# A change to a kernel

A Trainium2 kernel in Tile. Each change is traced through the code before it is run; then its result is given, and at the end why.

## The inputs

From the reference program:

~~~python
D_MODEL = 1024
BATCH = 1
SEQ = 2048
DEPTH = 1
CHUNK = 64
N_MEM = 256
D_MIX = D_MODEL
D_RNN = D_MIX // 2
D_ATT = D_MIX - D_RNN
N_RNN_BLOCKS = 8
RNN_BLOCK = D_RNN // N_RNN_BLOCKS
CONV_WIDTH = 4
RG_LRU_C = 8.0
N_ATT_HEADS = 8
ATT_HEAD_DIM = D_ATT // N_ATT_HEADS
LEFT_CHUNKS = 8
BAND = (LEFT_CHUNKS + 1) * CHUNK
REL_CLIP = 128
N_XHEADS = 4
XHEAD_DIM = D_MODEL // N_XHEADS
N_GROUPS = 4
EXPERTS_PER_GROUP = 8
N_EXPERTS = N_GROUPS * EXPERTS_PER_GROUP
TOP_K = 2
D_EXPERT = D_MODEL // 2
MOE_BLOCK = 128
D_IN_PROJ = 2 * D_RNN + 3 * D_ATT
EPS = 1e-6
NEG_INF = -1e30
kernel_name = 'hymba_style_streaming_hybrid_block'
~~~

The reference program's inputs, by name, type and shape:

~~~text
x: float32 [1, 2048, 1024]
mem: float32 [1, 256, 1024]
ln1_w: float32 [1, 1024]
w_in: float32 [1, 1024, 2560]
conv_w: float32 [1, 4, 512]
conv_b: float32 [1, 512]
rnn_wa: float32 [1, 8, 64, 64]
rnn_ba: float32 [1, 512]
rnn_wx: float32 [1, 8, 64, 64]
rnn_bx: float32 [1, 512]
rnn_lambda: float32 [1, 512]
rel_bias: float32 [1, 8, 257]
gn_rnn_w: float32 [1, 512]
gn_att_w: float32 [1, 512]
w_out: float32 [1, 1024, 1024]
ln2_w: float32 [1, 1024]
mem_norm_w: float32 [1024]
xq_w: float32 [1, 1024, 1024]
xk_w: float32 [1, 1024, 1024]
xv_w: float32 [1, 1024, 1024]
xo_w: float32 [1, 1024, 1024]
ln3_w: float32 [1, 1024]
router_group_w: float32 [1, 1024, 4]
router_group_b: float32 [1, 4]
router_expert_w: float32 [1, 4, 1024, 8]
router_expert_b: float32 [1, 4, 8]
expert_gate_w: float32 [1, 32, 1024, 512]
expert_up_w: float32 [1, 32, 1024, 512]
expert_down_w: float32 [1, 32, 512, 1024]
final_norm_w: float32 [1024]
~~~

## The kernel

This version passes the check below. Parts that the changes do not touch are left out, as marked.

~~~python
from contextlib import ExitStack
import numpy as np
import concourse.bass as bass
import concourse.tile as tile
from concourse import mybir
from concourse.bass import ds, MemoryType
from concourse.masks import make_identity
F32 = mybir.dt.float32
F32R = mybir.dt.float32r
BF16 = mybir.dt.bfloat16
I32 = mybir.dt.int32
U32 = mybir.dt.uint32
# ... lines 13 to 15 left out
ET = mybir.EngineType
PSUM = MemoryType.PSUM
DRAM = MemoryType.DRAM
P = 128
S = 2048
D = 1024
KC = D // P
TB = 512
NTB = S // TB
NT = S // P
# ... lines 26 to 28 left out
NE = 32
DE = 512
CAP = 2560
# ... lines 32 to 35 left out
PV = dict(ln1=(0, 8), ln2=(8, 8), memw=(16, 8), gn=(24, 8), convw=(32, 16), convb=(48, 4),
          ba=(52, 4), bx=(56, 4), lam=(60, 4), ln3=(64, 8))
NPV = 72
def f32(ap):
    return ap.bitcast(F32)
class K:
    def __init__(self, tc, a, out, dbg=None):
        self.tc, self.nc, self.a, self.out, self.dbg = tc, tc.nc, a, out, dbg or {}
    def mm3(self, ps, lh, ll, rh, rl, start, stop):
        mm = self.nc.tensor.matmul
        mm(ps, lh, rh, start=start, stop=False)
        mm(ps, lh, rl, start=False, stop=False)
        mm(ps, ll, rh, start=False, stop=stop)
# ... lines 49 to 57 left out
    def consts(self, cp, dp):
# ... lines 59 to 74 left out
        self.h3_d = dp.tile([S + P, D], F32, name="h3_d")
        self.acc_d = dp.tile([S + P, D], F32, name="acc_d")
        self.tab_d = dp.tile([NE * CAP, 2], I32, name="tab_d")
        self.lst_d = dp.tile([1, 2 * 64], I32, name="lst_d")
    def col(self, name, i):
        o, _ = PV[name]
# ... lines 81 to 94 left out
    def split_w(self, raw, shape, eng="mix", pool=None, lo=None):
        nc = self.nc
        wt = (pool or self.pw).tile([P, 2] + shape, F32R, name="w_hl", tag="w")
# ... lines 98 to 124 left out
    def make_h(self, t, rbs):
        nc, a = self.nc, self.a
        for k in range(KC):
            xt = self.pt2.tile([P, TB], F32, name="xt", tag="t2")
# ... lines 129 to 135 left out
    def memory_side(self, pm, between):
# ... lines 137 to 140 left out
        def load(nm, m):
            w = self.php.tile([P, KC, P], F32, name="wkv", tag="t4")
            nc.sync.dma_start(out=w, in_=a[nm][m])
            return w
        raw = []
# ... lines 146 to 151 left out
        rows = []
# ... lines 153 to 173 left out
        for nm in ("xk", "xv"):
# ... lines 175 to 177 left out
            for m in range(KC):
                if nm == "xk" and m == 0:
                    raw.pop(0)
                    wt = wt0
                else:
                    w = raw.pop(0) if raw else load(nm, m)
                    wt = [self.split_w(w[:, 4 * q:4 * q + 4], [4, P], pool=self.pmw) for q in range(2)]
# ... lines 185 to 199 left out
    def fold(self, kv):
# ... lines 201 to 204 left out
        def load():
            for nm in ("xqT", "xo"):
                for h in range(4):
                    raw = []
                    for k in range(2):
                        w = self.php.tile([P, D], F32, name="wqo", tag="t4")
                        nc.sync.dma_start(out=w, in_=a[nm][h, :, k])
                        raw.append(w)
                    for n in range(2):
                        yield [self.split_w(w[:, n * TB:(n + 1) * TB], [TB], pool=self.pmw, lo=eng)
                               for w, eng in zip(raw, (nc.vector, nc.gpsimd))]
# ... lines 216 to 222 left out
        nxt = [next(loads)]
# ... lines 224 to 285 left out
    def load_w(self, c, g):
        nc = self.nc
        wt = self.pw.tile([P, 2, KC, P], F32R, name="w_hl", tag="w")
        for q in range(2):
            ks = slice(4 * q, 4 * q + 4)
            w = self.pt2.tile([P, 4, P], F32, name="w_raw", tag="t2")
# ... lines 292 to 313 left out
    def step(self, c, t, st, wts, gh, gl, fill, h):
# ... lines 315 to 318 left out
        def run(g):
            r = None
            for r in self.proj(wts[g], h):
                fill(cnt[0])
                cnt[0] += 1
            return r
# ... lines 325 to 345 left out
        for gi in range(2):
            pg = self.psM.tile([P, TB], F32, name="pg", tag="m")
# ... lines 348 to 397 left out
    def attention(self, c, t, st, bias):
# ... lines 399 to 404 left out
        live = {}
# ... lines 406 to 418 left out
        def scores(hd, j):
# ... lines 420 to 433 left out
            nm = self.sm.tile([P, 1], F32, name="nm")
            nc.vector.tensor_scalar_mul(nm, mx, -1.0)
            ls = self.sm.tile([P, 1], F32, name="ls")
            nc.scalar.activation(pr[:, 0:n], pr[:, 0:n], AF.Exp, bias=nm, accum_out=ls)
# ... lines 438 to 441 left out
        def transp(hd, j):
            pr = live.pop((hd, j))
            if j % 2 == 0:
                live["P", hd, j // 2] = self.r2.tile([P, 2, 10, P], F32R, name="PT")
# ... lines 446 to 452 left out
            src = ptp[:, 0:n].rearrange("p (b q) -> p b q", q=P)
            nc.scalar.copy(PT[:, 0, s0:s0 + nb], src)
            nc.vector.tensor_sub(PT[:, 1, s0:s0 + nb], src, f32(PT[:, 0, s0:s0 + nb]))
        def out(hd, pr):
# ... lines 457 to 459 left out
            todo = []
            for u in (4, 3, 2, 1, 0, 5):
# ... lines 462 to 465 left out
                for l in range(2):
                    if u == 0:
                        todo.append((pav[:, 0], lh, PT[:, l, 0]))
                    elif u == 5:
                        todo.append((pav[:, 1], lh, PT[:, l, 9]))
                    else:
                        todo.append((pav, lh, PT[:, l, u:u + 5:4]))
            for ii, (o, lh, rh) in enumerate(todo):
                nc.tensor.matmul(o, lh, rh, start=(ii == 0), stop=(ii == len(todo) - 1))
            own = slice(64 * hd, 64 * hd + 64)
            oth = slice(64 - 64 * hd, 128 - 64 * hd)
            tmp = self.r2.tile([P, 2, P], F32, name="avt")
            nc.scalar.copy(tmp[own], pav[oth])
            nc.vector.tensor_add(ya[own, 2 * pr * P:(2 * pr + 2) * P].rearrange("p (b q) -> p b q", q=P), pav[own], tmp[own])
        def done():
            nc.gpsimd.dma_start(out=self.yT[t][:, 4 + c], in_=ya)
            self.acc_sq(1, t, c, ya)
        units = [(hd, j) for hd in range(2) for j in range(4)]
        slots = [[] for _ in range(13)]
        for i, (hd, j) in enumerate(units):
            slots[i].append(lambda hd=hd, j=j: scores(hd, j))
            slots[i + 3].append(lambda hd=hd, j=j: transp(hd, j))
            if j % 2 == 1:
                slots[i + 5].append(lambda hd=hd, j=j: out(hd, j // 2))
        slots[0].append(vprep)
        slots[12].append(done)
        return slots
    def acc_sq(self, grp, t, c, y):
        nc = self.nc
        d = self.q2_d[grp][t]
        sq = self.pt2.tile([P, TB], F32, name="sq", tag="t2")
        nc.gpsimd.tensor_tensor(sq, y, y, op=ALU.mult)
        if c > 0:
            pq = self.pt2.tile([P, TB], F32, name="sqp", tag="t2")
            nc.sync.dma_start(out=pq, in_=d)
            nc.gpsimd.tensor_tensor(sq, sq, pq, op=ALU.add)
        nc.gpsimd.dma_start(out=d, in_=sq)
    def wout_load(self, k):
        nc = self.nc
        w = self.php.tile([P, D], F32, name="wo_raw", tag="t4")
        nc.sync.dma_start(out=w, in_=self.a["w_out"][:, k])
        if k < 5:
            wt = self.pw.tile([P, 2, D], F32R, name="w_hl", tag="w")
            nc.scalar.copy(wt[:, 0], w)
            nc.gpsimd.tensor_tensor(wt[:, 1], w, f32(wt[:, 0]), op=ALU.subtract)
            self.wo.append((wt[:, 0], wt[:, 1]))
        else:
            th = self.php.tile([P, D], F32R, name="wo_h", tag="t4")
            tl = self.php.tile([P, D], F32R, name="wo_l", tag="t4")
            nc.scalar.copy(th, w)
            nc.vector.tensor_sub(tl, w, f32(th))
            self.wo.append((th, tl))
    def mix_load(self, ht):
        nc = self.nc
        t, hf = divmod(ht, 2)
        cs = slice(256 * hf, 256 * hf + 256)
        q = self.pt2.tile([P, 2, 256], F32, name="q2l", tag="t2")
        ys = []
        for grp in range(2):
            nc.sync.dma_start(out=q[:, grp], in_=self.q2_d[grp][t][:, cs])
            yt = self.php.tile([P, 4, 256], F32, name="yt", tag="t4")
            nc.sync.dma_start(out=yt, in_=self.yT[t][:, 4 * grp:4 * grp + 4, cs])
            ys.append(yt)
# ... lines 529 to 532 left out
        return ys, self.rstd(self.sm, pss, 512, 4, "r1")
    def mix(self, ld):
        nc = self.nc
        ys, r = ld
# ... lines 537 to 541 left out
        for g in range(KC):
            y = ys[g // 4][:, g % 4]
            nc.vector.scalar_tensor_tensor(y, y, self.col("gn", g), rv[:, g // 4], op0=ALU.mult, op1=ALU.mult)
            m = self.pt2.tile([P, 2, 256], F32R, name="mix", tag="t2")
            nc.scalar.copy(m[:, 0], y)
            nc.vector.tensor_sub(m[:, 1], y, f32(m[:, 0]))
            out.append(m)
        return out
    def out_tile(self, it, mx, fill=None):
        nc = self.nc
        i = it % 2
        xr = self.php.tile([P, D], F32, name="xrow", tag="t4")
        nc.sync.dma_start(out=xr, in_=self.a["x"][it * P:(it + 1) * P])
        tok = slice(i * P, (i + 1) * P)
        ss = self.sm.tile([P, 2], F32, name="ss1")
        for n in range(2):
            cs = slice(n * TB, (n + 1) * TB)
            if fill is None:
# ... lines 560 to 562 left out
            o = pool.tile([P, TB], F32, name="po", tag=tag)
            for k in range(KC):
                self.mm3(o, mx[k][:, 0, tok], mx[k][:, 1, tok], self.wo[k][0][:, cs], self.wo[k][1][:, cs],
                         k == 0, k == KC - 1)
                if fill is not None and k % 4 == 3:
                    fill()
            nc.vector.tensor_add(xr[:, cs], xr[:, cs], o)
            ins = nc.scalar.activation(o, xr[:, cs], AF.Square, accum_out=ss[:, n:n + 1])
# ... lines 571 to 573 left out
    def front(self, ctx2, after_attention):
        nc, tc, a = self.nc, self.tc, self.a
        with ExitStack() as ctx:
            E = ctx.enter_context
            self.sm = E(tc.tile_pool(name="f_sm", bufs=4))
            self.pt2 = E(tc.tile_pool(name="f_t2", bufs=21))
            self.php = E(tc.tile_pool(name="f_t4", bufs=12))
            self.pw = E(tc.tile_pool(name="f_w", bufs=5))
            self.psA = E(tc.tile_pool(name="f_psA", bufs=2, space=PSUM))
            self.psM = E(tc.tile_pool(name="f_psM", bufs=2, space=PSUM))
# ... lines 584 to 589 left out
            self.pmw = mem.enter_context(tc.tile_pool(name="f_memw", bufs=7, side="right"))
            self.psF = mem.enter_context(tc.tile_pool(name="f_psF", bufs=4, space=PSUM))
            wts, pre, mk = [], [], None
            def between(m):
# ... lines 594 to 596 left out
                elif m > 3:
                    pre.append(next(mk))
            kv = self.memory_side(pm, between)
            fold = self.fold(kv)
            slots = [[] for _ in range(20)]
            def first(i):
                for _ in range(6):
                    next(fold, None)
                if i == 5:
                    for _ in fold:
                        pass
                    mem.close()
                    self.psS = E(tc.tile_pool(name="f_psS", bufs=1, space=PSUM))
                    self.psT = E(tc.tile_pool(name="f_psT", bufs=1, space=PSUM))
                    self.r2 = R("r_2", 2)
                    self.r3 = R("r_3", 3)
                    self.r4 = R("r_4", 4)
            slots[:6] = [[lambda i=i: first(i)] for i in range(6)]
# ... lines 615 to 625 left out
            for c in range(NC4):
# ... lines 627 to 630 left out
                for t in range(NTB):
                    h = self.load_h(t) if c else pre + list(mk)
                    if c == 0 and t + 1 < NTB:
# ... lines 634 to 636 left out
                        for i in range(6, 10):
                            slots[i].append(lambda: pre.append(next(mk)))
                    if (c, t) == (1, 1):
                        slots[6].append(self.table_init)
                    if t == 0 and c:
                        slots[2].append(lambda c=c, w=wts: w.append(self.load_w(c, 4)))
                    if t == NTB - 1:
                        for k in range(4):
                            slots[2 + 2 * k].append((lambda k=k: nxt_w.append(self.load_w(c + 1, k))) if c + 1 < NC4
                                                    else (lambda k=k: self.wout_load(k)))
                        slots[5].append((lambda: nxt_g.append(gates(c + 1))) if c + 1 < NC4
                                        else (lambda: lds.append(self.mix_load(0))))
# ... lines 649 to 651 left out
                    self.step(c, t, st, wts, gts[0], gts[1], fill, h)
                    if t == 0:
                        for hd in range(2):
                            bt = self.r2.tile([P, 640], F32, name="bias")
                            nc.sync.dma_start(out=bt, in_=a["band"][2 * c + hd])
                            bias.append(bt)
                    new = self.attention(c, t, st, bias)
                    late = slots[10:]
                    slots = new + [[] for _ in range(10)]
                    for i, l in enumerate(late):
# ... lines 662 to 667 left out
            def fill2():
                if flat:
                    for f in flat.pop(0):
                        f()
            mx = self.mix(lds.pop(0))
# ... lines 673 to 675 left out
            for ht in range(8):
                if ht + 1 < 8:
                    lds.append(self.mix_load(ht + 1))
                for i in range(2):
                    it = 2 * ht + i
                    ins = self.out_tile(it, mx, fill2 if it < 4 else None)
                    if i == 0 and ht + 1 < 8:
                        nxt = self.mix(lds.pop(0))
                    if it == 3:
                        while flat:
# ... lines 686 to 688 left out
                    if it > 3:
                        with tc.issue_after(ins.ins if hasattr(ins, "ins") else ins):
                            next(load_A, None)
                mx = nxt
            for _ in load_A:
                pass
    def route_consts(self, cp):
# ... lines 696 to 700 left out
        nc.gpsimd.iota(self.rowbase, pattern=[[CAP, NE]], base=0, channel_multiplier=0,
# ... lines 702 to 711 left out
        self.run = cp.tile([P, NE], BF16, name="run")
        nc.vector.memset(self.run, 0.0)
# ... lines 714 to 719 left out
    def phase2(self):
        nc, tc, a = self.nc, self.tc, self.a
        with ExitStack() as ctx:
            p1 = ctx.enter_context(tc.tile_pool(name="p2_1", bufs=1, reuse_waits="tile"))
            p2 = ctx.enter_context(tc.tile_pool(name="p2_2", bufs=2, reuse_waits="tile"))
            p4 = ctx.enter_context(tc.tile_pool(name="p2_4", bufs=15, reuse_waits="tile"))
# ... lines 726 to 731 left out
            def load_VO():
                for k in range(KC):
                    vt = p1.tile([P, 2, D], F32R, name=f"vo{k}")
                    nc.sync.dma_start(out=f32(vt[:, 1]), in_=self.VO_d[:, k])
                    VO.append(vt)
            ln3 = p1.tile([P, D], F32, name="ln3")
            nc.sync.dma_start(out=ln3, in_=a["ln3"])
            rs2 = self.rstd(p1, self.ss2, D, NT, "rs2")
            T4 = lambda name, shape, dt=F32: p4.tile([P] + shape, dt, name=name, tag="t4")
            def transp_split(src, hi, lo, qs=(0, 1)):
                for q in qs:
                    pt = psT.tile([P, 4, P], F32, name="pt")
                    for k in range(4):
                        nc.tensor.transpose(pt[:, k], src[:, (4 * q + k) * P:(4 * q + k + 1) * P], self.ident)
                    nc.scalar.copy(hi[:, 4 * q:4 * q + 4], pt)
                    if lo is not None:
# ... lines 748 to 759 left out
            def stage_s(i, s, n):
                xh, xl = s["xT"]
                r = rs2[:, i:i + 1]
                if n == 0:
                    s["pr"] = T4("pr", [4, NMEM])
                    for nm in ("mx", "nm", "ls", "rl"):
                        s[nm] = p2.tile([P, 4], F32, name=nm, tag=nm)
                sc = psC.tile([P, 2, NMEM], F32, name="sc")
                pr = s["pr"]
                mx, nm, ls, rl = (s[n_] for n_ in ("mx", "nm", "ls", "rl"))
                hs = slice(2 * n, 2 * n + 2)
                for k in range(KC):
                    self.mm3(sc, xh[:, k], xl[:, k], At[k][:, 0, hs], At[k][:, 1, hs], k == 0, k == KC - 1)
                nc.vector.tensor_reduce(mx[:, hs], sc, axis=AX.X, op=ALU.max)
                nc.vector.tensor_scalar(nm[:, hs], mx[:, hs], r, -1.0, op0=ALU.mult, op1=ALU.mult)
                for h in range(2 * n, 2 * n + 2):
                    nc.scalar.activation(pr[:, h], sc[:, h % 2], AF.Exp, scale=r, bias=nm[:, h:h + 1],
# ... lines 777 to 785 left out
            def stage_v(i, s):
# ... lines 787 to 790 left out
                for n in range(2):
                    cs = slice(n * TB, (n + 1) * TB)
                    po = psP.tile([P, TB], F32, name="po")
                    for k in range(KC):
                        self.mm3(po, qh[:, k], ql[:, k], VO[k][:, 0, cs], VO[k][:, 1, cs], k == 0, k == KC - 1)
                    nc.vector.tensor_add(x2[:, cs], x1[:, cs], po)
                    nc.scalar.activation(x1[:, cs], x2[:, cs], AF.Square, accum_out=ss[:, n:n + 1])
                    s["x2"] = x2
                    if n == 0:
                        yield
                rows = slice(i * P, (i + 1) * P)
                nc.gpsimd.dma_start(out=self.acc_d[rows], in_=x2)
# ... lines 803 to 805 left out
                if i == NT - 1:
                    yield
                h3 = T4("h3", [D])
                nc.vector.scalar_tensor_tensor(h3, x2, r3, ln3, op0=ALU.mult, op1=ALU.mult)
                (nc.sync if i == NT - 1 else nc.gpsimd).dma_start(out=self.h3_d[rows], in_=h3)
                yield
            def stage_rt(i, s, qs=(0, 1)):
                if 0 in qs:
                    s["xt"] = T4("xt", [KC, P])
                transp_split(s["x2"], s["xt"], None, qs)
            def stage_rl(i, s):
                xt = s["xt"]
                pl = ps1.tile([P, 36], F32, name="pl", tag="ps1")
                for k in range(KC):
                    nc.tensor.matmul(pl, xt[:, k], self.wr[:, k], start=(k == 0), stop=(k == KC - 1))
                self.route(p2, ps1, i, pl, s["r3"])
            S_ = [{} for _ in range(NT + 1)]
# ... lines 823 to 827 left out
            for i in range(NT - 1):
# ... lines 829 to 841 left out
                if i + 2 < NT:
                    stage_t(i + 2, S_[i + 2])
                v = stage_v(i, S_[i])
                next(v)
                if i == NT - 2:
                    stage_p(i + 1, S_[i + 1])
                next(v)
            stage_rt(NT - 2, S_[NT - 2])
            v = stage_v(NT - 1, S_[NT - 1])
            next(v)
            stage_rl(NT - 2, S_[NT - 2])
            self.rstd(p2, self.ss2[:, 0:1], D, 1, "r3")
            stage_rt(NT - 1, S_[NT - 1], (0,))
            next(v)
            stage_rt(NT - 1, S_[NT - 1], (1,))
            stage_rl(NT - 1, S_[NT - 1])
            next(v)
    def route(self, p2, ps1, i, pl, r3):
# ... lines 860 to 862 left out
        nc.vector.scalar_tensor_tensor(lg[:, 0:4], pl[:, 0:4], r3, self.rb36[:, 0:4], op0=ALU.mult, op1=ALU.add)
        nc.vector.scalar_tensor_tensor(lg[:, 8:40], pl[:, 4:36], r3, self.rb36[:, 4:36], op0=ALU.mult, op1=ALU.add)
# ... lines 865 to 870 left out
        ge = p2.tile([P, 4], F32, name="ge")
        gs = p2.tile([P, 1], F32, name="gs")
        nc.scalar.activation(ge, lg[:, 0:4], AF.Exp, bias=ngm, accum_out=gs)
# ... lines 874 to 880 left out
        nc.vector.tensor_tensor(lgm, lg[:, 8:40].rearrange("p (g e) -> p g e", g=4),
                                pen.unsqueeze(2).to_broadcast([P, 4, 8]), op=ALU.add)
# ... lines 883 to 889 left out
        wt = p2.tile([P, 4], F32, name="wt")
        nm1 = p2.tile([P, 1], F32, name="nm1")
        nc.vector.tensor_scalar_mul(nm1, e8[:, 0:1], -1.0)
        nc.scalar.activation(wt[:, 2:3], e8[:, 1:2], AF.Exp, bias=nm1)
        nc.vector.tensor_scalar_add(wt[:, 3:4], wt[:, 2:3], 1.0)
        rw = p2.tile([P, 1], F32, name="rw")
        nc.vector.reciprocal(rw, wt[:, 3:4])
        nc.vector.tensor_mul(wt[:, 0:1], rw, gp)
        nc.vector.tensor_mul(wt[:, 1:2], wt[:, 0:1], wt[:, 2:3])
# ... lines 899 to 905 left out
        nc.tensor.matmul(pp, self.ones_b, self.run, start=False, stop=True)
        nc.vector.tensor_add(self.run, self.run, ms)
# ... lines 908 to 918 left out
        nc.vector.tensor_copy(pair[:, :, 1].bitcast(F32), wt[:, 0:2])
        st = [nc.gpsimd.indirect_dma_start(
            out=self.tab_d, out_offset=bass.IndirectOffsetOnAxis(ap=dsti[:, k:k + 1], axis=0),
            in_=pair[:, k], in_offset=None) for k in range(2)]
        self.tc.declare_no_dep(st[1].ins, st[0].ins, reason="a place in the lists each")
    def slots(self, cp):
        nc, tc = self.nc, self.tc
        with tc.tile_pool(name="sl", bufs=1, side="right") as p, tc.tile_pool(name="sl_ps", bufs=1, space=PSUM, side="right") as ps:
            pc = ps.tile([P, NE], F32, name="pc")
            nc.tensor.matmul(pc, self.ones_b, self.run, start=True, stop=True)
            pcc = ps.tile([NE, 1], F32, name="pcc")
            nc.tensor.matmul(pcc, self.run, self.ones_b[:, 0:1], start=True, stop=True)
# ... lines 931 to 941 left out
            pe = ps.tile([1, NE], F32, name="pe")
            nc.tensor.matmul(pe, self.iotap[0:NE], R, start=True, stop=True)
            self.es = cp.tile([1, NE], I32, name="es")
            nc.vector.tensor_copy(self.es, pe)
    def overflow(self, p, pt, st):
        nc = self.nc
        b1 = p.tile([NE, 1], F32, name="b1")
        nc.vector.tensor_scalar(b1, self.rank, 3.0, 64.0, op0=ALU.is_lt, op1=ALU.mult)
        b2 = p.tile([NE, 1], F32, name="b2")
        nc.vector.tensor_scalar(b2, self.rank, 16.0, 64.0, op0=ALU.is_lt, op1=ALU.mult)
        base = p.tile([NE, 1], F32, name="base")
        nc.vector.tensor_scalar(base, b1, b2, 128.0, op0=ALU.add, op1=ALU.add)
        j16 = p.tile([NE, 16], F32, name="j16")
        nc.vector.tensor_scalar(j16, self.iota32[0:NE, 0:16], 128.0, base, op0=ALU.mult, op1=ALU.add)
        f2 = p.tile([NE, 16], F32, name="f2")
        nc.vector.tensor_scalar(f2, j16, self.cnt, None, op0=ALU.is_lt)
        inc = p.tile([NE, 16], F32, name="inc")
        nc.vector.tensor_tensor_scan(inc, self.ones[0:NE, 0:16], f2, 0.0, op0=ALU.mult, op1=ALU.add)
        totb = p.tile([NE, 1], BF16, name="totb")
        nc.vector.tensor_copy(totb, inc[:, 15:16])
        po = pt[0:NE, 0:1]
        nc.tensor.matmul(po, self.tri[0:NE, 0:NE], totb, start=True, stop=True)
        pn = pt[0:1, 1:2]
        nc.tensor.matmul(pn, totb, self.ones_b[0:NE, 0:1], start=True, stop=True)
        self.n_over = p.tile([1, 2], I32, name="n_over")
        nc.vector.tensor_copy(self.n_over[:, 0:1], pn)
        nc.vector.tensor_scalar_min(self.n_over[:, 1:2], pn, 1.0)
        off = p.tile([NE, 1], F32, name="off")
        nc.vector.tensor_copy(off, po)
        od = p.tile([NE, 16], F32, name="od")
        nc.vector.scalar_tensor_tensor(od, inc, off, f2, op0=ALU.add, op1=ALU.mult)
        i64 = p.tile([NE, 64], F32, name="i64")
        nc.gpsimd.iota(i64, pattern=[[1, 64]], base=1, channel_multiplier=0, allow_small_or_imprecise_dtypes=True)
        val = p.tile([NE, 16], F32, name="val")
        nc.vector.tensor_scalar_mul(val, j16, 1.0 / 64)
        ecap = p.tile([NE, 1], F32, name="ecap")
        nc.vector.tensor_scalar_mul(ecap, self.iotap[0:NE], float(CAP // 64))
        nc.vector.tensor_scalar(val, val, ecap, None, op0=ALU.add)
        pl = pt[0:1, 128:256].rearrange("p (a b) -> p a b", a=2)
        sel = st[0:NE].rearrange("p (a b) -> p a b", a=16)
        for j in range(16):
            nc.vector.tensor_scalar(sel[:, j], i64, od[:, j:j + 1], None, op0=ALU.is_equal)
        for j in range(16):
            nc.tensor.matmul(pl[:, 0], val[:, j:j + 1], sel[:, j], start=(j == 0), stop=(j == 15))
        for j in range(16):
            nc.tensor.matmul(pl[:, 1], self.iotap[0:NE], sel[:, j], start=(j == 0), stop=(j == 15))
        li = p.tile([1, 2, 64], I32, name="li")
        nc.vector.tensor_copy(li, pl)
        nc.sync.dma_start(out=self.lst_d, in_=li.rearrange("p a b -> p (a b)"))
    def moe(self):
# ... lines 992 to 1001 stand in the diff
            p3f = pool("m_f", 1)
            psX = pool("m_psX", 1, space=PSUM)
            psG = pool("m_psG", 3, space=PSUM)
# ... lines 1005 to 1053 stand in the diff
                xv = b.xs[0:n].rearrange("p (k r) -> p k r", r=KC)
                for k in range(KC):
                    nc.tensor.transpose(px[:, k], xv[:, :, k], self.ident[0:n, 0:n])
                if n == P:
                    xh = p3.tile([P, KC, P], F32R, name="xh")
                    xl = p3.tile([P, KC, P], F32R, name="xl")
                    b.x = [(xh, 0), (xh, 1), (xl, 0)]
                else:
                    xr = pxr.tile([P, KC, P], F32R, name="xr")
                    xh, xl = xr[:, :, 0:n], xr[:, :, n:2 * n]
# ... lines 1064 to 1081 stand in the diff
                n = b.n
                lo = T2("lo", [P, DE])
                nc.scalar.copy(lo[0:n], pg[n:2 * n])
                nc.vector.tensor_add(lo[0:n], lo[0:n], pg[0:n])
                return lo
            def act(b, pg):
                n = b.n
                g = whole(b, pg, "g")
                th = T2("th", [P, DE])
                nc.scalar.activation(th[0:n], g[0:n], AF.Tanh, scale=0.5)
                nc.vector.scalar_tensor_tensor(th[0:n], th[0:n], 1.0, g[0:n], op0=ALU.add, op1=ALU.mult)
                b.sg = th
            def hmid(b, pu):
                n = b.n
                u = whole(b, pu, "u")
                nc.vector.scalar_tensor_tensor(b.sg[0:n], b.sg[0:n], b.wh[0:n], u[0:n], op0=ALU.mult, op1=ALU.mult)
            def htrans(b):
                n = b.n
                ph = psH.tile([P, 4, n], F32, name="ph", tag="ph")
                hv = b.sg[0:n].rearrange("p (k r) -> p k r", r=4)
                for k in range(4):
                    nc.tensor.transpose(ph[:, k], hv[:, :, k], self.ident[0:n, 0:n])
                if n == P:
                    hth = T2("hth", [P, 4, P], F32R)
                    htl = T2("htl", [P, 4, P], F32R)
                    b.h = [(hth, 0), (hth, 1), (htl, 0)]
                else:
                    ht = T2("ht", [P, 4, P], F32R)
                    hth, htl = ht[:, :, 0:n], ht[:, :, n:2 * n]
                    b.h = [(ht, 0), (ht, 1)]
                nc.scalar.copy(hth, ph)
                nc.vector.tensor_sub(htl, ph, f32(hth))
            def add_rows(b, ys, op=ALU.add):
# ... lines 1115 to 1147 stand in the diff
                ss = pti.tile([P, 1], F32, name="fss")
                nc.scalar.activation(f32(junk)[0:n].rearrange("p a b -> p (a b)"), src[0:n], AF.Square, accum_out=ss[0:n])
                r = self.rstd(pti, ss, D, 1, "fr")
                nc.vector.scalar_tensor_tensor(dst[0:n], src[0:n], r[0:n], fw[0:n], op0=ALU.mult, op1=ALU.mult)
            def out_rows(b, src):
                return nc.gpsimd.indirect_dma_start(out=self.out[0], in_=src[0:b.n], in_offset=None,
                                             out_offset=bass.IndirectOffsetOnAxis(ap=b.ti[0:b.n, 0:1], axis=0),
                                             bounds_check=S - 1, oob_is_err=False)
            def acc_rows(b, dst):
                nc.gpsimd.indirect_dma_start(out=dst[0:b.n], out_offset=None, in_=self.acc_d,
# ... lines 1158 to 1192 stand in the diff
                    nc.vector.tensor_add(b.rows[0:b.n], b.rows[0:b.n], ys[0:b.n])
                    norm(b.new, b.rows, b.n)
                def end(l):
                    for _ in l.step:
# ... lines 1197 to 1230 stand in the diff
                def step(n):
# ... lines 1232 to 1286 stand in the diff
                n = nc.values_load(self.n_over[0:1, 0:1], min_val=0, max_val=64)
                def listed(i, name, bound):
                    v = pti.tile([1, 1], I32, name="ue")
                    nc.sync.dma_start(out=v, in_=self.lst_d[:, ds(i, 1)])
                    return nc.values_load(v[0:1, 0:1], engines=[ET.SP], min_val=0, max_val=bound)
                with tc.For_i(0, n, 1) as i:
# ... lines 1293 to 1311 stand in the diff
    def dump(self, name, tiles):
        if name in self.dbg:
            for i, t in enumerate(tiles):
                self.nc.sync.dma_start(out=self.dbg[name][i], in_=t)
    def build(self, stop=9):
        tc = self.tc
        with ExitStack() as ctx:
            cp = ctx.enter_context(tc.tile_pool(name="const", bufs=1))
            dp = ctx.enter_context(tc.tile_pool(name="scr", bufs=1, space=DRAM))
            self.consts(cp, dp)
            self.rnn_consts(cp)
            self.route_consts(cp)
            with ExitStack() as c2:
                def load_A():
# ... lines 1326 to 1328 left out
                    for i, t in enumerate(self.x1_pre):
                        self.nc.sync.dma_start(out=t, in_=self.x1_d[i])
                    for k in range(KC):
                        t = pa.tile([P, 2, 4, NMEM], F32R, name=f"At{k}")
                        self.nc.scalar.dma_start(out=f32(t[:, 1]), in_=self.A_d[:, k])
                        self.At.append(t)
                        yield
# ... lines 1336 to 1343 left out
                self.dump("x2", [self.acc_d])
                self.dump("h3", [self.h3_d])
# ... lines 1346 to 1349 left out
def prep(inp):
# ... lines 1351 to 1354 left out
    o["xT"] = x.T.reshape(KC, P, NTB, TB).transpose(2, 1, 0, 3)
# ... lines 1356 to 1365 left out
    for gi, s in enumerate(("rnn_wa", "rnn_wx")):
# ... lines 1367 to 1372 left out
    def put(name, arr):
        st, n = PV[name]
        pv[:, st:st + n] = arr.reshape(n, P).T
    put("ln1", f("ln1_w")[0])
    put("ln2", f("ln2_w")[0])
    put("memw", f("mem_norm_w"))
    put("gn", np.concatenate([f("gn_rnn_w")[0], f("gn_att_w")[0]]))
    put("convw", f("conv_w")[0].reshape(4, 4, P).transpose(1, 0, 2))
    put("convb", f("conv_b")[0])
    put("ba", f("rnn_ba")[0])
    put("bx", f("rnn_bx")[0])
    put("lam", f("rnn_lambda")[0])
    put("ln3", f("ln3_w")[0])
# ... lines 1386 to 1391 left out
    o["wr"] = np.concatenate([f("router_group_w")[0], f("router_expert_w")[0].transpose(1, 0, 2).reshape(D, NE)],
                             axis=1).reshape(KC, P, 36).transpose(1, 0, 2)
# ... lines 1394 to 1396 left out
    o["gate"] = f("expert_gate_w")[0]
    o["up"] = f("expert_up_w")[0]
    o["down"] = f("expert_down_w")[0]
    return {k: np.ascontiguousarray(v, dtype=np.float32) for k, v in o.items()}
def kernel(**inputs):
# ... lines 1402 to 1405 left out
    for name, arr in prep(inputs).items():
        arrays[f"in_{name}_dram"] = arr
        aps[name] = nc.dram_tensor(f"in_{name}_dram", arr.shape, F32, kind="ExternalInput").ap()
# ... lines 1409 to 1413 left out
~~~

## The check

Each version is built for the chip and then run in the instruction-level simulator with its race detector on. The run must end, and the outputs must be finite and agree with the reference within bounds. A version can fail by a data race, a semaphore race, a deadlock, NaN or inf, wrong values, a read of memory that it has not written, or a refusal by the build. The simulator fills memory that was never written with NaN and refuses most reads of bytes that still belong to an earlier tile. Tile gives a tile its slot at its first write; tiles of one tag take their slots in the order in which the code first writes them, while other ready work may be reordered; a deadlock over slots is found when the kernel is built.

## Change 1, to the kernel above

~~~diff
--- before.py
+++ after.py
@@ -992,10 +992,11 @@
         nc, tc, a = self.nc, self.tc, self.a
         with ExitStack() as ctx:
             pool = lambda name, bufs, **kw: ctx.enter_context(tc.tile_pool(name=name, bufs=bufs, reuse_waits="tile", **kw))
-            praw = pool("m_raw", 3)
-            pw = pool("m_w", 7)
-            pti = pool("m_ti", 5)
-            p4 = pool("m_4", 3)
+            praw = pool("m_raw", 7)
+            pw = pool("m_w", 13)
+            pti = pool("m_ti", 8)
+            pxs = pool("m_xs", 2)
+            pys = pool("m_ys", 2)
             p2 = pool("m_2", 8)
             pxr = pool("m_xr", 2)
             p3 = pool("m_3", 3)
@@ -1005,49 +1006,59 @@
             psH = pool("m_psH", 1, space=PSUM)
             psY = pool("m_psY", 2, space=PSUM)
             T2 = lambda name, shape, dt=F32: p2.tile(shape, dt, name=name, tag="t2")
+            CH = 1024
             class Weights:
                 def __init__(w):
                     w.todo, w.raw, w.ready = [], [], []
+                    w.used, w.room = [], 13
                 def add(w, e):
-                    w.todo += [(nm, e, half) for nm in ("gate", "up", "down") for half in range(2)]
-                def load(w, eng=nc.sync):
-                    if w.todo:
-                        nm, e, half = w.todo.pop(0)
-                        raw = praw.tile([P, 2048], F32, name="w_raw")
+                    w.todo += [(nm, e, q) for nm in ("gate", "up", "down") for q in range(4)]
+                def load(w):
+                    while len(w.raw) < 7 and w.todo:
+                        nm, e, q = w.todo.pop(0)
+                        raw = praw.tile([P, CH], F32, name="w_raw")
                         src = a[nm][ds(e, 1)].rearrange("o (p r) f -> (o p) (r f)", p=P)
-                        eng.dma_start(out=raw, in_=src[:, half * 2048:(half + 1) * 2048])
+                        nc.sync.dma_start(out=raw, in_=src[:, q * CH:(q + 1) * CH])
                         w.raw.append(raw)
-                def split(w):
-                    if not w.raw:
+                def split(w, n=1):
+                    for _ in range(n):
                         w.load()
-                    if w.raw:
-                        raw = w.raw.pop(0)
-                        wt = pw.tile([P, 2, 2048], F32R, name="w_hl")
-                        for q in range(2):
-                            s_ = slice(q * 1024, (q + 1) * 1024)
-                            nc.scalar.copy(wt[:, 0, s_], raw[:, s_])
-                            nc.vector.tensor_sub(wt[:, 1, s_], raw[:, s_], f32(wt[:, 0, s_]))
-                        w.ready.append(wt)
-                        while len(w.raw) < 3 and w.todo:
+                        if w.raw and (len(w.used) < w.room or w.used[-w.room]):
+                            w.used.append(False)
+                            raw = w.raw.pop(0)
+                            wt = pw.tile([P, 2, CH], F32R, name="w_hl")
+                            nc.scalar.copy(wt[:, 0], raw)
+                            nc.vector.tensor_sub(wt[:, 1], raw, f32(wt[:, 0]))
+                            w.ready.append((wt, len(w.used) - 1))
                             w.load()
                 def take(w):
                     if not w.ready:
                         w.split()
                     return w.ready.pop(0)
+            class Matrix:
+                def __init__(m):
+                    m.q = []
+                def __getitem__(m, i):
+                    while len(m.q) <= i:
+                        m.q.append(w.take())
+                    return m.q[i][0]
+                def done(m, i):
+                    w.used[m.q[i][1]] = True
             class Blk:
                 pass
-            def gather(row, n):
+            def index(row, n):
                 b = Blk()
                 b.n = n
                 b.ti = pti.tile([P, 2], I32, name="ti")
                 nc.sync.dma_start(out=b.ti[0:n], in_=self.tab_d[ds(row, n)])
+                return b
+            def fetch(b):
+                n = b.n
+                b.xs = pxs.tile([P, D], F32, name="xs")
+                nc.gpsimd.indirect_dma_start(out=b.xs[0:n], out_offset=None, in_=self.h3_d,
+                                             in_offset=bass.IndirectOffsetOnAxis(ap=b.ti[0:n, 0:1], axis=0))
                 b.wh = pti.tile([P, 1], F32, name="wh")
                 nc.vector.tensor_scalar_mul(b.wh[0:n], b.ti[0:n, 1:2].bitcast(F32), 0.5)
-                xs = p4.tile([P, D], F32, name="xs", tag="t4")
-                nc.gpsimd.indirect_dma_start(out=xs[0:n], out_offset=None, in_=self.h3_d,
-                                             in_offset=bass.IndirectOffsetOnAxis(ap=b.ti[0:n, 0:1], axis=0))
-                b.xs = xs
-                return b
             def xtrans(b):
                 n = b.n
                 px = psX.tile([P, KC, n], F32, name="px", tag="px")
@@ -1064,18 +1075,21 @@
                     b.x = [(xr, 0), (xr, 1)]
                 nc.scalar.copy(xh, px)
                 nc.vector.tensor_sub(xl, px, f32(xh))
-            def gu(b, w0, w1):
+            def gu(b, m, mid=None, done=True):
                 pg = psG.tile([P, DE], F32, name="pg")
                 np_ = len(b.x)
                 for k in range(KC):
-                    wt = w0 if k < 4 else w1
-                    cs = slice((k % 4) * DE, (k % 4 + 1) * DE)
+                    wt = m[k // 2]
+                    cs = slice((k % 2) * DE, (k % 2 + 1) * DE)
                     for i, (x, l) in enumerate(b.x):
                         nc.tensor.matmul(pg, x[:, k], wt[:, l, cs], start=(k == 0 and i == 0),
                                          stop=(k == KC - 1 and i == np_ - 1))
-                    if k == 3:
-                        yield None
-                yield pg
+                    if k % 2:
+                        if done:
+                            m.done(k // 2)
+                        if k < KC - 1 and mid:
+                            mid(k // 2)
+                return pg
             def whole(b, pg, name):
                 if b.n == P:
                     return pg
@@ -1115,33 +1129,29 @@
                 nc.gpsimd.indirect_dma_start(out=self.acc_d, in_=ys[0:b.n], in_offset=None, compute_op=op,
                                              out_offset=bass.IndirectOffsetOnAxis(ap=b.ti[0:b.n, 0:1], axis=0),
                                              bounds_check=S - 1, oob_is_err=False)
-            def down(b, d0, d1, put=add_rows):
+            def down(b, m, put=add_rows, mid=None, done=True):
                 n = b.n
-                ys = p4.tile([P, D], F32, name="ys", tag="t4")
+                ys = pys.tile([P, D], F32, name="ys")
                 for nn in range(2):
                     o = psY.tile([P, TB], F32, name="py")
                     ps = [(k, i) for i in range(2) for k in range(4)] if len(b.h) == 2 else \
                         [(k, i) for k in range(4) for i in range(2)] + [(k, 2) for k in range(4)]
                     for j, (k, i) in enumerate(ps):
                         h, l = b.h[i]
-                        wt = d0 if k < 2 else d1
-                        cs = slice((k % 2) * D + nn * TB, (k % 2) * D + (nn + 1) * TB)
-                        nc.tensor.matmul(o, h[:, k], wt[:, l, cs], start=(j == 0), stop=(j == len(ps) - 1))
+                        nc.tensor.matmul(o, h[:, k], m[k][:, l, nn * TB:(nn + 1) * TB], start=(j == 0),
+                                         stop=(j == len(ps) - 1))
                     yv = ys[0:n, nn * TB:(nn + 1) * TB]
                     if n == P:
                         nc.scalar.copy(yv, o)
                     else:
                         nc.scalar.copy(yv, o[n:2 * n])
                         nc.vector.tensor_add(yv, yv, o[0:n])
-                    if nn == 0:
-                        yield
+                    if nn == 0 and mid:
+                        mid()
+                if done:
+                    for k in range(4):
+                        m.done(k)
                 put(b, ys)
-                yield
-            def run(gen):
-                r = None
-                for r in gen:
-                    pass
-                return r
             tail = []
             def norm(dst, src, n):
                 junk = pxr.tile([P, KC, P], F32R, name="xr")
@@ -1158,35 +1168,36 @@
                                              in_offset=bass.IndirectOffsetOnAxis(ap=b.ti[0:b.n, 0:1], axis=0))
             class Last:
                 def begin(l, blks):
-                    t = f32(pw.tile([P, 2, 2048], F32R, name="w_hl")).rearrange("p a (b d) -> p (a b) d", d=D)
                     l.blks = blks
+                    t = f32(pw.tile([P, 2, CH], F32R, name="w_hl"))
                     for i, b in enumerate(blks):
-                        b.rows, b.new = t[:, i], t[:, 2 + i]
+                        b.rows = t[:, i]
+                        b.new = pxs.tile([P, D], F32, name="xs")
                         acc_rows(b, b.rows)
                     l.step = l.steps()
                 def steps(l):
-                    tiles, half = [], []
+                    tiles = []
                     def load():
                         j = len(tiles)
-                        if j < 3:
-                            xt = praw.tile([P, 2, D], F32, name="w_raw")
+                        if j < 6:
+                            xt = praw.tile([P, CH], F32, name="w_raw").rearrange("p (b d) -> p b d", b=1)
+                            rows = slice(j * P, (j + 1) * P)
                         else:
-                            if not half:
-                                w = f32(pw.tile([P, 2, 2048], F32R, name="w_hl"))
-                                half.extend(w[:, q].rearrange("p (b d) -> p b d", d=D) for q in range(2))
-                            xt = half.pop(0)
-                        rows = slice(j * 2 * P, (j + 1) * 2 * P)
-                        nc.sync.dma_start(out=xt, in_=self.acc_d[rows].rearrange("(p b) d -> p b d", b=2))
-                        tiles.append((xt, self.out[0, rows].rearrange("(p b) d -> p b d", b=2)))
-                    for i in range(NT // 2):
-                        while len(tiles) < min(NT // 2, i + 7):
+                            xt = f32(pw.tile([P, 2, CH], F32R, name="w_hl"))
+                            rows = slice((2 * j - 6) * P, (2 * j - 4) * P)
+                        n = xt.shape[1]
+                        nc.sync.dma_start(out=xt, in_=self.acc_d[rows].rearrange("(p b) d -> p b d", b=n))
+                        tiles.append((xt, self.out[0, rows].rearrange("(p b) d -> p b d", b=n)))
+                    for i in range(11):
+                        while len(tiles) < min(11, i + 9):
                             load()
                         if i == 0:
                             yield
                         xt, o = tiles[i]
-                        for q in range(2):
+                        n = xt.shape[1]
+                        for q in range(n):
                             norm(xt[:, q], xt[:, q], P)
-                            if q:
+                            if q == n - 1:
                                 nc.sync.dma_start(out=o, in_=xt)
                             yield
                 def put(l, b, ys):
@@ -1197,34 +1208,32 @@
                         pass
                     st = [out_rows(b, b.new) for b in l.blks]
                     tc.declare_no_dep(st[1].ins, st[0].ins, reason="rows of other tokens")
-            def unit(w, blks, ahead=(), last=None):
-                g0, g1 = w.take(), w.take()
-                ge = gu(blks[0], g0, g1)
-                next(ge)
+            def unit(blks, ahead=(), last=None):
+                g, u, d = Matrix(), Matrix(), Matrix()
                 pend = tail.pop() if tail else None
+                def pump(q):
+                    w.split()
+                def first(q):
+                    if q == 1 and pend:
+                        htrans(pend[0])
+                    if q < 2 or not pend:
+                        w.split()
+                one = len(blks) == 1
+                act(blks[0], gu(blks[0], g, first, one))
                 if pend:
-                    htrans(pend[0])
-                w.split()
-                act(blks[0], next(ge))
-                w.split()
-                if pend:
-                    run(down(*pend))
-                w.split()
+                    down(*pend, mid=w.split)
+                    w.split()
+                else:
+                    w.split()
                 for b in blks[1:]:
-                    act(b, run(gu(b, g0, g1)))
+                    act(b, gu(b, g, lambda q: w.split() if q == 1 else None))
                 for b in ahead[0:1]:
                     xtrans(b)
-                u0, u1 = w.take(), w.take()
-                ge = gu(blks[0], u0, u1)
-                next(ge)
                 w.split()
-                hmid(blks[0], next(ge))
-                for b in ahead[1:]:
-                    xtrans(b)
-                w.split()
-                d0, d1 = w.take(), w.take()
                 put = add_rows
                 if last:
+                    while w.raw:
+                        w.split()
                     last.begin(blks)
                     put = last.put
                     next(last.step)
@@ -1232,55 +1241,61 @@
                     if last:
                         for _ in range(n):
                             next(last.step)
-                if len(blks) == 2:
-                    ge = gu(blks[1], u0, u1)
-                    next(ge)
-                    htrans(blks[0])
-                    step(2)
-                    hmid(blks[1], next(ge))
-                    w.split()
-                    dn = down(blks[0], d0, d1, put)
-                    next(dn)
-                    htrans(blks[1])
+                hmid(blks[0], gu(blks[0], u, pump, one))
+                for b in ahead[1:]:
+                    xtrans(b)
+                w.split()
+                if not one:
+                    def mid(q):
+                        if q == 1:
+                            htrans(blks[0])
+                        step(1)
+                        w.split()
+                    hmid(blks[1], gu(blks[1], u, mid))
+                    down(blks[0], d, put, lambda: (step(1), w.split()), False)
                     step(1)
-                    next(dn)
-                    dn = down(blks[1], d0, d1, put)
-                    step(1)
-                    next(dn)
-                    step(1)
-                    run(dn)
                 else:
-                    tail.append((blks[0], d0, d1))
-                    w.split()
+                    w.split(2)
+                d[3]
+                tail.append((blks[-1], d, put))
+            def drain():
+                b, d, put = tail.pop()
+                htrans(b)
+                down(b, d, put)
             order = [0, 16] + [r for q in range(1, 16) for r in (32 - q, q)]
             order.remove(LAST)
             order.append(LAST)
             def expert(i):
-                if i < NE:
-                    e = nc.values_load(self.es[0:1, order[i]:order[i] + 1], engines=[ET.SP], min_val=0, max_val=NE - 1)
-                    w.add(e)
-                    return e
-            def blocks(e, s):
+                if i >= NE:
+                    return []
+                e = nc.values_load(self.es[0:1, order[i]:order[i] + 1], engines=[ET.SP], min_val=0, max_val=NE - 1)
+                w.add(e)
+                s = order[i]
                 sizes = [P, P] if s < 3 else [P, 64] if s < 16 else [P]
-                return [gather(e * CAP + j * P, n) for j, n in enumerate(sizes)]
+                return [index(e * CAP + j * P, n) for j, n in enumerate(sizes)]
             fw = p3f.tile([P, D], F32, name="fw")
             w = Weights()
-            e = expert(0)
-            cur = blocks(e, order[0])
+            cur = expert(0)
+            for b in cur:
+                fetch(b)
             w.load()
+            nxt = expert(1)
             for b in cur:
                 xtrans(b)
             last = Last()
             for i in range(NE):
-                e = expert(i + 1)
-                nxt = blocks(e, order[i + 1]) if e is not None else []
-                unit(w, cur, nxt, last if i + 1 == NE else None)
-                cur = nxt
+                for b in nxt:
+                    fetch(b)
+                after = expert(i + 2)
+                unit(cur, nxt, last if i + 1 == NE else None)
+                cur, nxt = nxt, after
                 if i == 0:
                     nc.sync.dma_start(out=fw, in_=a["fw"])
-                    self.overflow(p3f, psG.tile([P, DE], F32, name="pg"), p4.tile([P, D], F32, name="ov", tag="t4"))
+                    self.overflow(p3f, psG.tile([P, DE], F32, name="pg"), pys.tile([P, D], F32, name="ov", tag="ys"))
+            drain()
             last.end()
             some = nc.values_load(self.n_over[0:1, 1:2], min_val=0, max_val=1)
+            w.room = 12
             with tc.For_i(0, some, 1):
                 for b in last.blks:
                     add_rows(b, b.rows, ALU.bypass)
@@ -1293,19 +1308,18 @@
                     u = listed(i, "u", (NE * CAP - P) // 64)
                     e = listed(i + 64, "e", NE - 1)
                     w.add(e)
-                    b = gather(u * 64, P)
+                    b = index(u * 64, P)
+                    fetch(b)
                     xtrans(b)
-                    unit(w, [b])
-                    b, d0, d1 = tail.pop()
-                    htrans(b)
-                    run(down(b, d0, d1))
+                    unit([b])
+                    drain()
                 with tc.For_i(0, n, 1) as i:
                     b = Blk()
                     b.n = P
                     b.ti = pti.tile([P, 2], I32, name="ti")
                     u = listed(i, "u", (NE * CAP - P) // 64)
                     nc.sync.dma_start(out=b.ti, in_=self.tab_d[ds(u * 64, P)])
-                    xs = p4.tile([P, D], F32, name="xs", tag="t4")
+                    xs = pxs.tile([P, D], F32, name="xs")
                     acc_rows(b, xs)
                     norm(xs, xs, P)
                     out_rows(b, xs)
~~~

### Trace

1. Hunks in order.
 - Pools: `praw` 3 to 7, `pw` 7 to 13, `pti` 5 to 8; `p4` (3 slots) is replaced by `pxs` 2 and `pys` 2.
 - `Weights`: chunks of 1024 columns, four per matrix, with a `used`/`room` gate before each `pw` tile. `Matrix` is new.
 - `gather` becomes `index` (`ti`) plus `fetch` (`xs`, `wh`).
 - `gu` and `down` are plain functions with `mid` and `done`.
 - `Last`: `rows` in a `pw` tile, `new` in `pxs`, 11 step tiles.
 - `unit`: `tail` now also carries the second block; `drain` is new.
 - Driver: `expert(i + 2)` runs ahead, and `room = 12` holds in the overflow loop.

2. Space per partition.
 - Old: 3 x 8192 + 7 x 16384 + 3 x 4096 = 24576 + 114688 + 12288 = 151552 B.
 - New: 7 x 4096 + 13 x 8192 + 4 x 4096 = 28672 + 106496 + 16384 = 151552 B.
 - The net change is zero except three more slots for each tag of `pti`, whose printed tiles are [P,1] or [P,2]. That is well under a few KiB. The full total cannot be formed here, and growth is small.

3. Chunk indexing.
 - Gate is 1024 x 512. `(p r) f` with p=128 gives r=8, so 4096 columns, and chunk q holds r = 2q and 2q+1. `m[k // 2]` with `(k % 2) * DE` reads r=k: k=0 chunk 0 column 0, k=3 chunk 1 column 512, k=7 chunk 3 column 512.
 - Down is 512 x 1024 with r=4, so chunk k is r=k, and `m[k][:, l, nn * TB:...]` matches `hv[:, :, k]`.
 - Matmul operands stay in SBUF with outputs [P,512] fp32, one bank each. Values agree.

4. Can `take` pop an empty `ready`? A split of chunk number n needs `used[n-13]`.
 - With 12 chunks per expert e, G3 (12e+3) needs the previous expert's G2, and U3 (12e+7) needs its U2. Both are marked in the previous unit, by the last block's `gu`.
 - D0 (12e+8) needs the previous U3. D3 (12e+11) needs the previous D2, marked by `down(*pend, mid=w.split)`, which precedes every read of `d`.
 - First trip: numbers 0 to 11 have `len(w.used) < 13`, so they are free; number 12 is too.
 - Each needed chunk can therefore be split when asked for, and a refused split concerns only chunks further ahead.

5. Does `done` fire before the last read?
 - Two blocks: the first `gu` gets `one`=False, and the second uses the default True, so G and U are marked after the second block's matmuls of that chunk.
 - D: `down(blks[0], d, put, ..., False)` leaves it, and the tail's `down` marks after both halves.
 - One block: the marks come in its only `gu`. A `pw` slot's next tile thus always follows the old readers in program order, so Tile's release wait has no cycle.

6. `while w.raw: w.split()` could spin for ever if the gate stays shut. At i=31 `expert(33)` returns [], so only the last expert's chunks remain. The highest needs the previous D2, marked by the pending `down` earlier in this unit. Every pass pops one, and the loop ends with raw and todo empty.

7. `pw` slots in `Last`, which do not pass through `used`.
 - At `begin`, G is released, since all blocks ran the gate product. Live are U 4 + D 4 + rows 1 = 9. The first `next(last.step)` loads tiles 0 to 8: six in `praw` (of 7, all free) and three in `pw`, 12 live.
 - `mid(0)` normalises tile 0. `mid(1)` loads tile 9, 13 live. `mid(2)` loads tile 10, a fourteenth, but U0 to U2 have by then had their last matmuls in this same `gu`. It waits on earlier matmuls that do not wait on it.
 - Rows: j=0..5 cover 0 to 6P; j=6 covers 6P to 8P; j=10 covers 14P to 16P. All 16 are covered once.
 - Yields: 1 + 6 + 10 = 17 against 1 + 3 + 1 + 1 = 6 taken, so no early StopIteration.

8. Is `acc_d` complete when `begin` reads it? The previous expert's tail `down` ran `add_rows` earlier in this unit, and every other add of the main loop came before that. Both last blocks use `last.put`, carried through the tail tuple. The Trainium skill warns that accumulating DMAs beside another access of the same bytes need the earlier DMA's semaphore. These accesses carry no `declare_no_dep`, so Tile orders them on `acc_d`. The only exemption printed here is between the two `out_rows`, over two blocks of one expert's list, whose tokens differ.

9. `pxs`, two slots. `fetch` of the next expert at the start of trip i follows both transposes of the current blocks, done in trip i-1. In the last trip `nxt` is empty, and the two `b.new` take the two slots. They are last read in `last.end()`, before the loops. `b.new` is written by `norm` on rows 0:n, and `out_rows` reads 0:n.

10. `ti`, 8 slots. At `expert(i + 2)` the tail holds 1, current 2, next 2, new 2, so 7. `wh` is written in `fetch` before `hmid`. Its lifetime is shorter.

11. `p3` with 3 slots: current two plus `ahead[0]` make 3. `xtrans` of `ahead[1]` comes after `hmid(blks[0], ...)`, which ends the first current block. `pxr`: the second current block and `ahead[1]`, or a norm's junk, make 2.

12. The `t2` tag, 8 slots. The pending `sg` with its `hth` and `htl` is 3, and the current `th` follows. Later two `sg`, `hth`, `htl` and a `lo` make 5. `psG` has 3, `psH` 1 and `psY` 2, each drained by the next copies. `px` is untouched.

13. Overflow loop. `rows` is needed inside the outer loop, so 12 slots remain. `used[-12]` at the first split is the last expert's G0. The twelve splits meet its G, U and D, all True since `drain()` precedes them. At most 12 + 1 = 13 tiles are live. `tail` is empty on entry and emptied again by `drain()`, so the traced body is self-contained. `xs` takes one of two free slots.

14. Names. `Matrix` and `unit` use the closure `w`, assigned before the first call. `mid=w.split` is called without arguments and `n` defaults to 1. `first` and `pump` accept q. `b.xs` is set by `fetch` before each `xtrans`. The `ov` tile shares tag `ys` at equal size. Index values read ahead stay on SP, where both weight and `ti` DMAs are issued. About one more expert value is live, and the register limit is not printed.

15. Weighing. No fault was found. The riskiest new access is the fourteenth `pw` tile at `mid(2)` in the last unit, closed by the matmuls of U0 to U2 that precede `mid(k // 2)`. Next is the gate on D3, closed by the pending `down`. The forecast is a pass, with the remaining doubt on register use and the small `pti` growth.

Verdict before the run: it passes the check (chance of passing: 82 in 100).

### Result

The version passed the check. It also gave the right result on a Trainium2 chip.

## Why change 1 passed

A near version deadlocked:

~~~text
DeadlockException: Deadlock detected!
Tile w_hl_23000 (needed by I-22928, BassTileLoopBlock from kernel.py::1304) is waiting for a slot of tag 'w_hl' (without tag= or offset=, a tile's tag is its name) of pool 'm_w' (bufs=13); only 2 of that tag's slots are held (by w_hl_22561, w_hl_22565), but this control-flow block can't start until as many are free as its body uses.
If the tiles on a line above must be live at the same time, raise bufs= for their tag or give some of them another tag.
  line 1421, in kernel: with tile.TileContext(nc) as tc:
~~~

From that version to this one:

~~~diff
--- before.py
+++ after.py
@@ -1011,5 +1011,5 @@
                 def __init__(w):
                     w.todo, w.raw, w.ready = [], [], []
-                    w.used = []
+                    w.used, w.room = [], 13
                 def add(w, e):
                     w.todo += [(nm, e, q) for nm in ("gate", "up", "down") for q in range(4)]
@@ -1024,5 +1024,5 @@
                     for _ in range(n):
                         w.load()
-                        if w.raw and (len(w.used) < 13 or w.used[-13]):
+                        if w.raw and (len(w.used) < w.room or w.used[-w.room]):
                             w.used.append(False)
                             raw = w.raw.pop(0)
@@ -1170,7 +1170,8 @@
                 def begin(l, blks):
                     l.blks = blks
-                    for b in blks:
-                        t = f32(pw.tile([P, 2, CH], F32R, name="w_hl"))
-                        b.rows, b.new = t[:, 0], t[:, 1]
+                    t = f32(pw.tile([P, 2, CH], F32R, name="w_hl"))
+                    for i, b in enumerate(blks):
+                        b.rows = t[:, i]
+                        b.new = pxs.tile([P, D], F32, name="xs")
                         acc_rows(b, b.rows)
                     l.step = l.steps()
@@ -1256,4 +1257,5 @@
                 else:
                     w.split(2)
+                d[3]
                 tail.append((blks[-1], d, put))
             def drain():
@@ -1294,4 +1296,5 @@
             last.end()
             some = nc.values_load(self.n_over[0:1, 1:2], min_val=0, max_val=1)
+            w.room = 12
             with tc.For_i(0, some, 1):
                 for b in last.blks:
~~~

The weakest place is entry to the overflow loop with `w_hl` tiles still held. `add_rows(b, b.rows, ALU.bypass)` inside the first `For_i` keeps the `rows` storage alive. The body takes one expert: 4 gate, 4 up and 4 down chunks, 12 tiles of `w_hl` in a pool of 13.

The near version made one `w_hl` tile per block, with `b.rows, b.new = t[:, 0], t[:, 1]`. The message shows two held, `w_hl_22561` and `w_hl_22565`. They are these two, since after `last.end()` no other earlier `w_hl` tile is read. That leaves 11 free for 12. The deciding rule comes from the message: the block "can't start until as many are free as its body uses".

The passing version puts both blocks' rows in one tile, `b.rows = t[:, i]`, and moves `b.new` to `pxs`. One held plus 12 is exactly 13.

`w.room = 12` appears to change nothing here. At the body's splits, `used[-12]` and `used[-13]` both name chunks already marked, so the split sequence is the same with 13.

`d[3]` guards something else. For a one-block expert, `down` runs only in the next unit. Without that line `d` would still be empty, and the next `g` would take the old down chunks from `w.ready`. That wrong-value fault was not run separately.

The trace in hindsight. The forecast was right. Step 13 decided it: `rows` held across the outer loop, 12 slots left, "At most 12 + 1 = 13 tiles are live". No step that the verdict rests on is false. Two side remarks are inexact, without effect. Step 2 says that the printed `pti` tiles are [P,1] or [P,2], but `ue` is [1,1]. Step 8 calls the exemption between the two `out_rows` the only one printed, but `route` also prints a `declare_no_dep`, on the writes to `tab_d`, which does not touch `acc_d`. Step 15 ranked the fourteenth tile at `mid(2)` as the riskiest access; the near run points to loop entry instead. The trace never asked why `d[3]` stands before `tail.append`, so the order in which matrices pop `w.ready` for one-block experts was left unexamined. Step 7 rests on the last expert having two blocks, which `st[1]` supports though `LAST` is left out. The pass settles the doubts about register use and `pti` growth for this build.

To carry over. When tiles stay live across a Tile loop whose body allocates from the same tag, add the held slots to all the slots that the body uses and compare the sum with `bufs`. When a consumer of a shared FIFO is deferred, check that its items are popped before the next consumer starts.
